# A change to a kernel

A Trainium2 kernel in raw Bass. Each change is traced through the code before it is run; then its result is given, and at the end why.

## The inputs

From the reference program:

~~~python
D_MODEL = 1024
BATCH = 1
SEQ = 512
DEPTH = 1
CHUNK = 64
N_LEFT_CHUNKS = 8
BAND = (N_LEFT_CHUNKS + 1) * CHUNK
A_HEADS = 8
A_HEAD_DIM = 64
A_WIDTH = A_HEADS * A_HEAD_DIM
REL_CLIP = 256
B_HEADS = 8
B_HEAD_DIM = 64
B_WIDTH = B_HEADS * B_HEAD_DIM
IDX_HEADS = 8
IDX_DIM = 32
TOPK_MAX = 256
Q_BLOCK = 128
ROPE_THETA = 500000.0
ROT_DIM_B = B_HEAD_DIM // 4
ROT_DIM_IDX = IDX_DIM // 4
EPS = 1e-6
NEG = -1e30
SPLIT_SIZES = (
    A_WIDTH, A_WIDTH, A_WIDTH, A_WIDTH,
    B_WIDTH, B_HEAD_DIM, B_HEAD_DIM, B_WIDTH,
    IDX_HEADS * IDX_DIM, IDX_DIM, IDX_HEADS,
    D_MODEL, D_MODEL,
)
IN_WIDTH = sum(SPLIT_SIZES)
DEPTH_2 = 2
N_MIXERS = 2
N_A_LAYERS = (DEPTH_2 + 1) // 2
N_B_LAYERS = DEPTH_2 // 2
HG_HEADS = 6
HG_KDIM = 128
HG_VDIM = 128
HG_CHUNK = 64
HG_F = HG_HEADS * HG_KDIM
HG_V = HG_HEADS * HG_VDIM
MLA_HEADS = 6
MLA_Q_LORA = 384
MLA_KV_LORA = 256
MLA_NOPE = 128
MLA_ROPE = 64
MLA_QK = MLA_NOPE + MLA_ROPE
MLA_VDIM = 128
ROPE_THETA_2 = 10000.0
MIX_W = 768
def setup_inputs(seed=0):
    out = dict(first_inputs(seed))
    for name, value in second_inputs(seed + 1).items():
        if name != "x":
            out[name + "_2"] = value
    return out
def setup_inputs(seed=0):
    import zlib
    import numpy as np
    out = dict(_drawn_inputs(seed))
    spreads = {}
    factors = {'norm_gain': 3.452,
     'b_merge': 8.0,
     'rel_bias': 5.569,
     'mix_norm_g_2': 3.402,
     'ffn_norm_g_2': 2.84,
     'mem_norm_g_2': 8.0,
     'mem_q_norm_g_2': 8.0,
     'mem_k_norm_g_2': 8.0,
     'conv_b_2': 2.913,
     'hg_lb_logits_2': 2.902,
     'hg_out_norm_g_2': 4.622,
     'mla_qa_norm_g_2': 8.0,
     'mla_kva_norm_g_2': 8.0,
     'mla_q_norm_g_2': 8.0,
     'mla_k_norm_g_2': 8.0}
    for name, (base, spread) in spreads.items():
        noise = np.random.default_rng([zlib.crc32(name.encode()), seed]).standard_normal(out[name].shape)
        drawn = base * np.exp(spread * noise) if base else spread * noise
        out[name] = __import__('jax').numpy.asarray(drawn.astype(out[name].dtype))
    for name, factor in factors.items():
        out[name] = (out[name] * factor).astype(out[name].dtype)
    return out
~~~

## The kernel

This version passes the check below. Parts that the changes do not touch are left out, as marked.

~~~python
from contextlib import ExitStack
import numpy as np
import concourse.bass as bass
from concourse import mybir
F32 = mybir.dt.float32
F32R = mybir.dt.float32r
I32 = mybir.dt.int32
I8 = mybir.dt.int8
ALU = mybir.AluOpType
ACT = mybir.ActivationFunctionType
P = 128
TOK = 512
NT = TOK // P
D = 1024
KD = D // P
# ... lines 16 to 21 left out
DH = 64
NHEAD = 8
IDXH = 8
IDXD = 32
MEM = 256
# ... lines 27 to 44 left out
        self.slabs, self.banks, self.kts, self.empties = slabs, banks, kts, empties
        self.done = slabs[-1] + 1
def plan_stream():
    jobs, emptied, n, u = {}, [], 0, 0
    count = {"act": 0, "dve": 0}
    def add(name, nslab, nbank, kts, who):
        nonlocal n, u
        jobs[name] = Job(list(range(n, n + nslab)), list(range(u, u + nbank)), kts, who)
        n += nslab
        u += nbank
# ... lines 55 to 62 stand in the diff
    for k in range(4):
        add(f"ka{k}", 1, 1, KD, "act")
    add("va", 4, NT, KD, "act")
# ... lines 66 to 111 left out
    for k in range(2):
        add(f"uv{k}", 1, NT, 2, "act")
    ffn(1)
# ... lines 115 to 121 stand in the diff
    for group, names, parts, m, nt in (("mk", [f"mk{l}{k}" for l in range(2) for k in range(2)], 1, 2, MEM // P),
                                       ("qm0", ["qm00", "qm01"], 1, 2, NT), ("ho", [f"ho{h}" for h in range(HG)], 1, 1, NT),
                                       ("cq", ["cq"], 3, 1, NT), ("ckv", ["ckv"], 2, 1, NT),
                                       ("qm1", ["qm10", "qm11"], 1, 2, NT), ("qn", [f"qn{h}" for h in range(MLH)], 2, 1, NT),
                                       ("kn", [f"kn{h}" for h in range(MLH)], 1, 1, NT)):
        groups[group] = (len(groups), names, m, nt)
# ... lines 128 to 134 left out
HEADS, GROUPS = plan_heads()
# ... lines 136 to 141 left out
def build(nc, stream, xt_in, memt_in, pars, convp, consts, rope_tabs, toep, masks8, resets, cz_in, pos_in, out):
    with ExitStack() as ctx:
        BASE = 16512
        KB = 1024
        def at(name, shape, kb, dt=F32):
            return nc.alloc_sbuf_tensor_at(name, shape, dt, offset=BASE + int(kb * KB))
        def bank(name):
            return ctx.enter_context(nc.psum_tensor(name, [P, TOK], F32))
        def sem(name):
            return ctx.enter_context(nc.semaphore(name))
# ... lines 152 to 157 left out
        CONST = at("CONST", [P, 7, P], 80)
        IDENT, ONES, BONES, ROTB, ROTI, ROTM, CHB = (CONST[:, i, :] for i in range(7))
# ... lines 160 to 164 left out
        PB = at("PB", [P, 3, TOK], 94)
        PT = at("PT", [P, 2, TOK], 100)
        SQ = at("SQ", [P, 2, TOK], 104)
        RS = at("RS", [P, TOK], 108)
        TMP = at("TMP", [P, 2, TOK], 110)
# ... lines 170 to 188 left out
        VB = at("VB", [P, NT, DH], A0 + 64)
        IW = at("IW", [P, NT, IDXH], A0 + 65)
# ... lines 191 to 199 left out
        MKT = [at(f"MKT{l}", [P, 2, MEM], A0 + 84 + 4 * l) for l in range(2)]
# ... lines 201 to 204 left out
        HB = at("HB", [P, HG, TOK], A0 + 16)
# ... lines 206 to 215 left out
        RESET = at("RESET", [P, TOK], A0 + 82)
# ... lines 217 to 238 left out
        DB = [bank(f"DB{i}") for i in range(4)]
        SC = [bank(f"SC{i}") for i in range(2)]
        TB = bank("TB")
        OB = bank("OB")
        RB = [TB, OB]
        RH = [RS, SB[:, 1, :]]
# ... lines 245 to 258 left out
        act_emptied = sem("act_emptied")
# ... lines 260 to 267 left out
        sq_done = sem("sq_done")
        ss_done = sem("ss_done")
        std_done = sem("std_done")
        rs_ready = sem("rs_ready")
        rs_spread = sem("rs_spread")
# ... lines 273 to 278 stand in the diff
        x_new = sem("x_new")
        rot_done = sem("rot_done")
# ... lines 281 to 291 left out
        o_out = sem("o_out")
# ... lines 293 to 296 left out
        hs_done = sem("hs_done")
# ... lines 298 to 317 left out
        arena_free = sem("arena_free")
        gain_done = sem("gain_done")
        cv_g = sem("cv_g")
# ... lines 321 to 326 stand in the diff
                    for e in range(2):
                        r = slice(DH * e, DH * e + DH)
                        w = P * (i + 1)
                        h = 2 * p + e
# ... lines 331 to 337 stand in the diff
                for i in range(NT):
                    for e in range(2):
                        r = slice(DH * e, DH * e + DH)
                        w = P * (i + 1)
                        off = {1: 0, 2: 256, 3: 640}.get(i, 0)
# ... lines 343 to 349 stand in the diff
            for p in range(2):
                for i in range(NT):
                    for e in range(2):
                        r = slice(DH * e, DH * e + DH)
                        h = 2 * p + e
# ... lines 355 to 361 stand in the diff
                r = slice(DH * (h % 2), DH * (h % 2) + DH)
                for i in range(NT):
                    w = P * (i + 1)
                    yield dict(qk=[(QN[:, h, P * i:P * i + P], KN[:, h, 0:w]),
# ... lines 366 to 372 stand in the diff
                         ("l", list(steps_l())), ("m1", list(steps_m(1)))):
            for s in it:
# ... lines 375 to 380 stand in the diff
        def _(sp):
            for j in range(RING):
                sp.dma_start(RAW[:, j, :], stream[j]).then_inc(raw_in[j], 16)
            with sp.Fori(1, NSLAB // RING) as it:
                for j in range(RING):
                    sp.wait_ge(lo_done, it * RING + (j - RING + 1))
                    sp.dma_start(RAW[:, j, :], stream[bass.ds(it * RING + j, 1)].rearrange("o p n -> (o p) n")
                                 ).then_inc(raw_in[j], 16)
            for m in range(KD):
                sp.wait_ge(dve_emptied, EMPTIED[JOBS[f"dn1{m}"].banks[0]][1])
# ... lines 391 to 393 left out
        def _(pool):
            def low(j, n):
                s = j % SPLIT
                pool.wait_ge(hi_done, n + 1)
                nc.gpsimd.tensor_tensor(WL[:, s, :], RAW[:, j, :], WH[:, s, :].bitcast(F32),
                                        ALU.subtract).then_inc(lo_done, 1)
# ... lines 400 to 436 left out
        def _(pe):
# ... lines 438 to 442 left out
            def feature_job(*args, **kw):
                for _ in feature_tiles(*args, **kw):
                    pass
# ... lines 446 to 463 left out
            def packed_job(name, operands):
# ... lines 465 to 468 left out
                for a, (hi, lo) in enumerate(operands):
                    wait_empty(job.banks[a])
# ... lines 471 to 478 left out
            def token_job(name, hi, lo, n, tiles=NT, xready=None):
                job = JOBS[name]
                per = job.kts // len(job.slabs)
                for j, sl in enumerate(job.slabs):
                    pe.wait_ge(lo_done, sl + 1)
                    s = sl % SPLIT
                    for kk in range(per):
                        k = j * per + kk
                        if xready is not None:
                            pe.wait_ge(xl_done, xready + k + 1)
                        for t in range(tiles):
                            if k == 0:
                                wait_empty(job.banks[t])
                            o = DB[job.banks[t] % 4][:, 0:n]
                            c, ts = slice(n * kk, n * kk + n), slice(P * t, P * t + P)
                            mm(o, hi(k)[:, ts], WH[:, s, c], start=(k == 0), stop=False)
                            mm(o, lo(k)[:, ts], WH[:, s, c], start=False, stop=False)
                            last = mm(o, hi(k)[:, ts], WL[:, s, c], start=False, stop=(k == job.kts - 1))
                    last.then_inc(slab_used, 1)
            def xh(k):
                return XH[:, k, :]
            def xl(k):
                return XL[:, k, :]
            def sum_cols(o, sq, mat, start=True, stop=True):
                m, nt = mat.shape[-1], sq.shape[-1] // P
                for t in range(nt):
                    last = mm(o[:, m * t:m * t + m], sq[:, P * t:P * t + P], mat, start=start and t == 0,
                              stop=stop and t == nt - 1)
                return last
            def spread(o, src):
                for t in range(src.shape[-1] // P):
# ... lines 510 to 526 stand in the diff
                        next(beside, None)
                    if k < n:
                        s = seg[k]
                        if s["g"] >= 2:
                            pe.wait_ge(bm_done, s["g"] - 1)
                        for a, (l, r) in enumerate(s["qk"]):
                            last = mm(SC[s["g"] % 2][:, 0:s["w"]], l, r, start=(a == 0), stop=(a == len(s["qk"]) - 1))
                        last.then_inc(qk_done, 1)
                    if 2 <= k < n + 2:
                        s = seg[k - 2]
                        if tb_read is not None and k == 2:
                            pe.wait_ge(*tb_read)
                        pe.wait_ge(nrm_done, s["g"] + 1)
                        if s["g"]:
                            pe.wait_ge(pt_done, s["g"])
                        for t in range(s["w"] // P):
                            last = nc.tensor.transpose(TB[:, P * t:P * t + P], PB[:, s["g"] % 3, P * t:P * t + P], IDENT)
                        last.then_inc(tr_done, 1)
# ... lines 545 to 552 stand in the diff
                        last.then_inc(pv_done, 1)
            def rotate(r, mat, src, ready):
                pe.wait_ge(*ready)
                if r >= 2:
                    pe.wait_ge(roped, r - 1 if r < 8 else r)
                mm(RB[r % 2 if r < 8 else 0][:, :], mat, src, start=True, stop=True).then_inc(rot_done, 1)
            def emptied(name):
                return act_emptied, EMPTIED[JOBS[name].banks[-1]][1]
            def head_sum(group, a, part=0):
                q0, names, m, nt = GROUPS[group]
                bank_, c0 = SUMS_AT[group]
                idxs = HEADS[names[a]][1]
                c = c0 + m * nt * a
                o, idx = bank_[:, c:c + m * nt], idxs[part]
                mat = BONES[:, 0:P:DH] if m == 2 else ONES[:, 0:1]
                sq = (TMP[:, a % 2, :] if group in ("qm0", "ho") else square_at(idx))[:, 0:P * nt]
                pe.wait_ge(hs_sq, idx + 1)
                if group == "kn":
                    if a == 0:
                        pe.wait_ge(kpe_sq, 1)
                    sum_cols(o, sq, mat, a == 0, False)
                    sum_cols(o, PB[:, 2, :], BONES[:, 0:1], False, a == MLH - 1).then_inc(hs_ss, 1)
                    return
                many = group == "qn"
                if many and part == 1:
                    mat = BONES[:, DH * (a % 2):DH * (a % 2) + 1]
                last = sum_cols(o, sq, mat, part == 0 and (a == 0 or not many),
                                part == len(idxs) - 1 and (a == MLH - 1 or not many))
                if not (many and part == 1 and a % 2 == 0):
                    last.then_inc(hs_ss, 1)
            def head_spread(name, bank_=None):
                q = HEADS[name][0]
                pe.wait_ge(hs_bc, q + 1)
                if q >= 2 and name[:2] != "ho":
                    pe.wait_ge(hs_done, q - 1)
                group = name[:2] if name[:2] in GROUPS else name[:3] if name[:3] in GROUPS else name
                n = P * GROUPS[group][3]
                src = HB[:, int(name[2]), :] if group == "ho" else (RS, RESET)[q % 2] if group == "qm0" else RH[q % 2]
                spread(bank_ if bank_ is not None else (SC[1], OB)[q % 2], src[:, 0:n]).then_inc(hs_rb, 1)
# ... lines 592 to 601 stand in the diff
            rotate(2, ROTI, IK[:, :], emptied("ik"))
            rotate(3, ROTB, KBT[:, :], emptied("kb"))
            feature_job("qa1", xh, xl)
# ... lines 605 to 618 left out
            for g in ("qb", "ga", "gb"):
                for k in range(4):
                    feature_job(f"{g}{k}", xh, xl)
            for k in range(KD):
                feature_job(f"za{k}", xh, xl)
                if k >= 4:
                    rotate(k, ROTB, QB[:, k - 4, :], emptied(f"qb{k - 4}"))
# ... lines 626 to 632 stand in the diff
                packed_job(f"pab{k}", [(lambda j: YAH[:, j, :], lambda j: YAL[:, j, :]),
                                       (lambda j: YBH[:, j, :], lambda j: YBL[:, j, :])])
            pe.drain().then_inc(arena_free, 1)
            pe.wait_ge(zb_used, KD)
            for k in range(KD):
                feature_job(f"o1_{k}", lambda j: MH[:, j, :], lambda j: ML[:, j, :])
# ... lines 639 to 645 left out
            for l in range(2):
                for k in range(2):
                    feature_job(f"mk{l}{k}", lambda j: XH[:, j, MEM * l:MEM * l + MEM],
                                lambda j: XL[:, j, MEM * l:MEM * l + MEM], n=MEM, xready=XLB[1] + KD * l)
# ... lines 650 to 666 stand in the diff
                token_job(f"hv{k}", xh, xl, 384)
            fill = ["qm00", "qm01"] + [f"hg{k}" for k in range(HG)]
            n = 0
            pe.wait_ge(*emptied("hv1"))
            for h in range(HG):
                for l in range(10):
# ... lines 673 to 676 left out
                    if h == HG - 1 and l in (4, 5):
                        pe.wait_ge(*emptied("hg4"))
# ... lines 679 to 698 left out
                    if l == 0:
                        beside = [feature_tiles(fill.pop(0), xh, xl) for _ in range(2 if h < 2 else 1)]
# ... lines 701 to 831 left out
            pe.wait_ge(hs_done, HEADS["kn5"][0] + 1)
            pe.wait_ge(*emptied("uv1"))
            attention(segments["l"])
            attention(segments["m1"])
            pe.wait_ge(o_out, 18)
            tail(1, lambda j: YH1[:, j, :], lambda j: YL1[:, j, :], 6)
        @block.scalar
        def _(act):
            A = nc.scalar.activation
            split_next = [0]
            def high(n, turn=0, turns=0):
# ... lines 843 to 845 left out
                A(WH[:, n % SPLIT, :], RAW[:, n % RING, :], ACT.Copy).then_inc(hi_done, 1)
# ... lines 847 to 850 left out
            def job_ready(name):
                split_past(name)
                act.wait_ge(slab_used, JOBS[name].done)
            def evac(name, dst, func=ACT.Copy, t=0, width=TOK, **kw):
# ... lines 855 to 867 stand in the diff
                for l, base in halves:
                    for k in range(KD):
                        if ni == 1 and k % 4 == 3:
                            split_past(f"o1_{2 + 2 * l + k // 4}")
                        act.wait_ge(xt_done, base + k + 1)
                        A(XH[:, k, n * l:n * l + n], TMP[:, k % 2, 0:n], ACT.Copy).then_inc(xh_done, 1)
            def head_square(idx, src, n=TOK):
                if idx >= QN0 + 4:
                    act.wait_ge(hs_ss, idx - 3)
                elif idx >= QN0:
                    act.wait_ge(hs_ss, QN0)
                elif idx >= 2:
                    act.wait_ge(hs_ss, idx - 1)
                A(square_at(idx)[:, 0:n], src, ACT.Square).then_inc(hs_sq, 1)
            def group_std(group, scale, eps):
                g, names, m, nt = GROUPS[group]
                act.wait_ge(hs_ss, HEADS[names[-1]][1][-1] + 1)
                if g >= 2:
                    act.wait_ge(hs_bc, HEADS[list(GROUPS.values())[g - 1][1][0]][0])
                bank_, c = SUMS_AT[group]
                n = m * nt * len(names)
                A(HR[:, g % 2, 0:n, 0], bank_[:, c:c + n], ACT.Sqrt, scale=scale,
                  bias=col("eps", eps)).then_inc(hs_std, len(names))
            def attention(seg, after=None):
                n = len(seg)
                for k in range(n + 2):
                    if k >= 2:
                        s = seg[k - 2]
                        g = s["g"]
                        act.wait_ge(tr_done, g + 1)
                        if g >= 2:
                            act.wait_ge(pv_done, g - 1)
                        A(PT[:, g % 2, 0:s["w"]], TB[:, 0:s["w"]], ACT.Copy).then_inc(pt_done, 1)
                    if k < n:
                        s = seg[k]
                        g = s["g"]
                        act.wait_ge(bm_done, g + 1)
                        if g >= 3:
                            act.wait_ge(tr_done, g - 2)
                        A(PB[:, g % 3, 0:s["w"]], SB[:, g % 2, 0:s["w"]], ACT.Exp, scale=-1.0,
                          bias=ST[:, g % 4:g % 4 + 1], accum_out=ST[:, 8 + g % 4:9 + g % 4]).then_inc(exp_done, 1)
                        if after is not None:
                            after(s)
# ... lines 911 to 922 left out
            A(LBC[:, 0:18], LBC[:, 0:18], ACT.Exp).then_inc(lb_e, 1)
            act.wait_ge(x_in, 16 * KD)
# ... lines 925 to 935 stand in the diff
            evac("qa0", QA[:, 0, :], scale=DH ** -0.5)
            evac("qa1", QA[:, 1, :], scale=DH ** -0.5)
            n = 0
            for i in range(1, NT):
                w = P * (i + 1)
                for h in range(IDXH):
# ... lines 942 to 944 left out
                    A(SB[:, n % 2, 0:w], SC[n % 2][:, 0:w], ACT.Relu).then_inc(irelu_done, 1)
# ... lines 946 to 963 left out
            def next_bias(s):
                if s["kind"] == "a" and s["last"] and s["grp"] < 2:
                    act.dma_start(TP[:, s["grp"], :, :], toep[s["grp"] + 2]).then_inc(toep_in[s["grp"]], 16)
# ... lines 967 to 972 left out
            act.wait_ge(arena_free, 1)
# ... lines 974 to 980 left out
            norm(1, lambda k: MRAW[:, k, :], lambda k: None, MEM, ((0, XTB[1]), (1, XTB[1] + KD)))
            split_past(f"o1_{KD - 1}")
            norm(2, None, None, halves=())
            for l in range(2):
                for k in range(2):
# ... lines 986 to 999 stand in the diff
                A(HK[:, k, :], b[:, :], ACT.Sigmoid, scale=-1.0).then_inc(act_emptied, 1)
            for k in range(HG):
                evac(f"hq{k}", HQ[:, k, :], ACT.Silu)
            act.wait_ge(lb_done, 1)
            for k in range(HG):
                act.wait_ge(act_emptied, EMPTIED[JOBS[f"hf{k}"].banks[0]][1])
                A(HB[:, k, :], HB[:, k, :], ACT.Ln, scale=LBC[:, 30 + k:31 + k], bias=LBC[:, 24 + k:25 + k]).then_inc(hf_ln, 1)
# ... lines 1007 to 1010 left out
            def head_out(h):
                act.wait_ge(ho_mm, h + 1)
                A(HQ[:, h, :], OB[:, :], ACT.Copy).then_inc(ho_out, 1)
                act.wait_ge(ho_out, h + 1)
                square(h + 2, HQ[:, h, :])
            def square(use, src):
                if use >= 2:
                    act.wait_ge(hs_ss, sq0 + use - 1)
                A(TMP[:, use % 2, :], src, ACT.Square).then_inc(hs_sq, 1)
            for h in range(HG):
                for l in range(7):
                    act.wait_ge(lv_e, 8 * h + l + 1)
                    A(SB[:, l % 2, :], SB[:, l % 2, :], ACT.Exp).then_inc(lv_x, 1)
# ... lines 1024 to 1026 left out
                A(SQ[:, h % 2, :], HB[:, h, :], ACT.Exp).then_inc(lv_x, 1)
                A(SB[:, 1, :], SB[:, 1, :], ACT.Exp).then_inc(lv_x, 1)
                if h == 0:
                    for k in range(2):
                        evac(f"qm0{k}", QM[:, k, :])
                    act.wait_ge(act_emptied, EMPTIED[JOBS["qm01"].banks[0]][1])
# ... lines 1033 to 1096 left out
            def evacuated(name, t=0):
                act.wait_ge(act_emptied, EMPTIED[JOBS[name].banks[t]][1])
# ... lines 1099 to 1108 left out
            A(PB[:, 2, :], KPE[:, :], ACT.Square).then_inc(kpe_sq, 1)
# ... lines 1110 to 1131 left out
        def _(dve):
            V = nc.vector
            chain = [0]
            def link(ins):
# ... lines 1136 to 1141 stand in the diff
                V.tensor_copy(RS[:, 0:n].rearrange("p (t n) -> p t n", n=P), NR[:, 0:nt, :].broadcast_to([P, nt, P])
# ... lines 1143 to 1150 stand in the diff
                    if a < len(srcs):
                        src, gain, _ = srcs[a]
                        if base + a >= 2:
                            dve.wait_ge(xl_done, base + a - 1)
                        V.scalar_tensor_tensor(TMP[:, a % 2, 0:n], src, gain, SC[1][:, 0:n], ALU.mult, ALU.mult).then_inc(xt_done, 1)
                    if a:
                        src, _, (k, c) = srcs[a - 1]
                        dve.wait_ge(xh_done, base + a)
                        V.tensor_tensor(XL[:, k, c], TMP[:, (a - 1) % 2, 0:n], XH[:, k, c].bitcast(F32),
                                        ALU.subtract).then_inc(xl_done, 1)
            def x_norm(ni, gain):
                norm(ni, [(X[:, k, :], col(gain, k), (k, slice(0, TOK))) for k in range(KD)])
            def split_out(hi, lo, src, signal=None):
                link(V.tensor_copy(hi, src))
                last = V.tensor_tensor(lo, src, hi.bitcast(F32), ALU.subtract)
                if signal is None:
                    link(last)
                else:
                    last.then_inc(signal, 1)
            def rope(r, x, cos, sin):
# ... lines 1171 to 1175 left out
                V.tensor_tensor(x, x, TMP[:, 0, :], ALU.add).then_inc(roped, 1)
            def add_to_x(name, k):
                j = JOBS[name]
                dve.wait_ge(slab_used, j.done)
                V.tensor_tensor(X[:, k, :], X[:, k, :], DB[j.banks[0] % 4][:, :], ALU.add).then_inc(dve_emptied, 1)
                dve.wait_ge(dve_emptied, EMPTIED[j.banks[0]][1])
                sq = PB[:, 2, :] if k == 0 else PB[:, 1, :]
# ... lines 1183 to 1189 stand in the diff
                n = m * nt * len(names)
                link(V.reciprocal(HR[:, g % 2, 0:n, 0], HR[:, g % 2, 0:n, 0]))
            def head_copy(group, a, dst=None):
                g, names, m, nt = GROUPS[group]
                q = HEADS[names[a]][0]
# ... lines 1195 to 1201 left out
            def head_root(name, n=TOK):
                q = HEADS[name][0]
                dve.wait_ge(hs_rb, q + 1)
# ... lines 1205 to 1220 stand in the diff
                    if k < n:
                        s = seg[k]
                        g = s["g"]
                        if s["kind"] == "a" and s["first"]:
                            dve.wait_ge(toep_in[s["grp"] % 2], 16 * (1 + s["grp"] // 2))
                        dve.wait_ge(qk_done, g + 1)
                        if g >= 2:
                            dve.wait_ge(exp_done, g - 1)
                        V.tensor_tensor_reduce(out=SB[:, g % 2, 0:s["w"]], in0=SC[g % 2][:, 0:s["w"]], in1=s["bias"],
                                               scale=-1.0, scalar=3.0e38, op0=ALU.add, op1=ALU.min,
                                               accum_out=ST[:, g % 4:g % 4 + 1]).then_inc(bm_done, 1)
                    if 1 <= k <= n:
                        s = seg[k - 1]
                        g = s["g"]
                        dve.wait_ge(exp_done, g + 1)
                        link(V.reciprocal(ST[:, 16 + g % 4:17 + g % 4], ST[:, 8 + g % 4:9 + g % 4]))
# ... lines 1237 to 1243 stand in the diff
            lg = [PAR[:, c0 + HG * j:c0 + HG * j + HG] for j in range(3)]
            mx, lb, om = LBC[:, 18:24], LBC[:, 24:30], LBC[:, 30:36]
# ... lines 1246 to 1249 left out
            V.tensor_tensor(LBC[:, 12:18], lg[2], mx, ALU.subtract).then_inc(lb_e, 1)
# ... lines 1251 to 1256 left out
            V.tensor_scalar(mx, om, float(P ** -0.5), None, ALU.mult).then_inc(lb_done, 1)
# ... lines 1258 to 1291 left out
            dve.wait_ge(o_out, 8)
            for k in range(KD):
                j = JOBS[f"pab{k}"]
                dve.wait_ge(slab_used, j.done)
                V.tensor_tensor(TMP[:, 0, :], DB[j.banks[0] % 4][:, :], ZA[:, k, :], ALU.mult).then_inc(dve_emptied, 1)
                dve.wait_ge(act_emptied, EMPTIED[JOBS[f"zb{k}"].banks[0]][1])
                V.tensor_tensor(TMP[:, 1, :], DB[j.banks[1] % 4][:, :], SQ[:, k % 2, :], ALU.mult).then_inc(dve_emptied, 1)
                dve.wait_ge(dve_emptied, EMPTIED[j.banks[1]][1])
# ... lines 1300 to 1304 left out
            norm(1, [(MRAW[:, k, :], col(f"mem{l}", k), (k, slice(MEM * l, MEM * l + MEM)))
                     for l in range(2) for k in range(KD)])
            for k in range(2, KD):
                add_to_x(f"o1_{k}", k)
            dve.wait_ge(std_done, 3)
# ... lines 1310 to 1316 stand in the diff
                for k in range(2):
                    if 2 * l + k < 3:
# ... lines 1319 to 1326 stand in the diff
                dve.wait_ge(hf_ln, k + 1)
                link(V.tensor_scalar(HK[:, k, :], HK[:, k, :], LBC[:, 18 + k:19 + k], None, ALU.mult))
                link(V.tensor_tensor_scan(HB[:, k, :], RESET[:, :], HB[:, k, :], 0.0, ALU.mult, ALU.add))
            V.drain().then_inc(decays_ready, 1)
            link(V.memset(PT[:, :, :], 0.0))
            link(V.tensor_copy(MSK[:, :, :], MSKI[:, :, :]))
            dve.wait_ge(act_emptied, EMPTIED[JOBS["hq5"].banks[0]][1])
            def query_norm(k):
                r = DB[(JOBS["hg5"].banks[0] + k + 1) % 4][:, :]
                dve.wait_ge(hs_rb, HEADS[f"qm0{k}"][0] + 1)
                V.scalar_tensor_tensor(QM[:, k, :], QM[:, k, :], col("mq0"), r, ALU.mult, ALU.mult).then_inc(hs_done, 1)
# ... lines 1338 to 1412 left out
            def tail(l, ni, gain):
# ... lines 1414 to 1420 left out
                V.drain().then_inc(cv_g, 2)
                with dve.Fori(0, FF // 2) as it:
                    for jj in range(2):
                        pair = it * 2 + (base + jj)
                        for e, dst in ((0, SB), (1, PB)):
# ... lines 1426 to 1428 left out
                            dve.wait_ge(cv_i, it * 4 + (2 * base + j + 1))
                            V.scalar_tensor_tensor(y[:, 1:TOK], u[:, 0:TOK - 1], w[:, 4 * e + 1:4 * e + 2], y[:, 1:TOK],
                                                   ALU.mult, ALU.add).then_inc(dve_chain, 1)
                            dve.wait_ge(dve_chain, it * 6 + (c0 + 3 * jj + e + 1))
                            V.scalar_tensor_tensor(y[:, 2:TOK], u[:, 0:TOK - 2], w[:, 4 * e:4 * e + 1], y[:, 2:TOK],
                                                   ALU.mult, ALU.add).then_inc(dve_emptied, 1)
                        dve.wait_ge(dve_emptied, it * 4 + (d0 + 2 * jj + 1))
                        dve.wait_ge(cv_s, pair + 1)
                        V.tensor_tensor(TMP[:, jj, :], PT[:, jj, :], PB[:, jj, :], ALU.mult).then_inc(cv_g, 1)
# ... lines 1438 to 1440 left out
                        V.tensor_copy(gh, TMP[:, jj, :]).then_inc(dve_chain, 1)
                        dve.wait_ge(dve_chain, it * 6 + (c0 + 3 * jj + 3))
                        V.tensor_tensor(gl, TMP[:, jj, :], gh.bitcast(F32), ALU.subtract).then_inc(g_done, 1)
# ... lines 1444 to 1447 left out
                with dve.Fori(0, KD // 4) as it:
                    for j in range(4):
                        dve.wait_ge(slab_used, it * 12 + (s0 + 3 * j + 3))
                        x = X[:, bass.ds(it * 4 + j, 1), :].rearrange("p o n -> p (o n)")
                        V.tensor_tensor(x, x, DB[(u0 + j) % 4][:, :], ALU.add).then_inc(dve_emptied, 1)
                        if l == 0:
                            dve.wait_ge(dve_emptied, it * 4 + EMPTIED[u0 + j][1])
                            V.tensor_tensor(PB[:, 1, :], x, x, ALU.mult).then_inc(dve_chain, 1)
                            dve.wait_ge(dve_chain, it * 8 + (c1 + 2 * j + 1))
                            V.tensor_tensor(PB[:, 2, :], PB[:, 2, :], PB[:, 1, :], ALU.add).then_inc(dve_chain, 1)
# ... lines 1458 to 1464 stand in the diff
            dve.wait_ge(pos_ready, 16)
            link(V.tensor_copy(PT[:, 0, :], POSI[:, :]))
            link(V.tensor_scalar(PT[:, 1, :], PT[:, 0, :], col("inv"), None, ALU.mult))
            ang = PT[:, 1, :]
            for i, (dst, quarter) in enumerate(((PB[:, 0, :], 0.0), (PB[:, 2, :], 0.25))):
# ... lines 1470 to 1482 left out
            dve.wait_ge(hs_done, HEADS["cq"][0] + 1)
# ... lines 1484 to 1489 left out
            dve.wait_ge(hs_done, HEADS["ckv"][0] + 1)
            dve.wait_ge(act_emptied, EMPTIED[JOBS["kpe"].banks[0]][1])
# ... lines 1492 to 1495 left out
            for k in range(2):
                r = head_root(f"qm1{k}")
                V.scalar_tensor_tensor(QM1[:, k, :], QM1[:, k, :], col("mq1"), r, ALU.mult, ALU.mult).then_inc(hs_done, 1)
# ... lines 1499 to 1503 left out
            for h in range(MLH):
# ... lines 1505 to 1508 left out
                V.scalar_tensor_tensor(QR[half, h // 2, :], QR[half, h // 2, :], col("qn", 1)[half], r[half], ALU.mult,
                                       ALU.mult).then_inc(hs_done, 1)
            dve.wait_ge(hs_done, HEADS["qn5"][0] + 1)
# ... lines 1512 to 1515 left out
            for h in range(MLH):
# ... lines 1517 to 1520 left out
                V.tensor_tensor(KR[half, h // 2, :], KPR[half, :], r[half], ALU.mult).then_inc(hs_done, 1)
# ... lines 1522 to 1524 left out
def host_layout(inputs):
# ... lines 1526 to 1529 left out
    qa, ka, va, ga, qb, kb, vb, gb, iq, ik, iw, za, zb = (w_in[:, o[i]:o[i + 1]] for i in range(13))
# ... lines 1531 to 1533 left out
    def feature(name, w):
        t = tiles(w)
        for a, n in enumerate(JOBS[name].slabs):
            part = t[:, 8 * a:8 * a + 8, :]
            stream[n, :, :part.shape[1] * P] = part.reshape(P, -1)
# ... lines 1539 to 1541 left out
    def token(name, w):
        t, slabs = tiles(w), JOBS[name].slabs
        per = t.shape[1] // len(slabs)
        for a, n in enumerate(slabs):
            part = t[:, per * a:per * a + per, :]
# ... lines 1547 to 1553 stand in the diff
    feature("kb", np.concatenate([kb] * 2, 1))
    for name, w in (("qa", qa), ("ka", ka), ("qb", qb), ("ga", ga), ("gb", gb)):
        for k in range(4):
            feature(f"{name}{k}", c(w, k))
    token("va", va)
# ... lines 1559 to 1658 left out
def kernel(**inputs):
# ... lines 1660 to 1663 left out
    for name, a in host_layout(inputs).items():
        a = np.ascontiguousarray(a)
        arrays[f"in_{name}_dram"] = a
        args.append(nc.dram_tensor(f"in_{name}_dram", a.shape, mybir.dt.from_np(a.dtype), kind="ExternalInput").ap())
# ... lines 1668 to 1672 left out
~~~

## The check

Each version is built for the chip and then run in the instruction-level simulator with its race detector on. The run must end, and the outputs must be finite and agree with the reference within bounds. A version can fail by a data race, a semaphore race, a deadlock, NaN or inf, wrong values, a read of memory that it has not written, or a refusal by the build. The simulator fills memory that was never written with NaN and refuses most reads of bytes that still belong to an earlier tile. The race detector takes semaphore waits and drains, with what follows from them, as order. Queue order serves between TensorE's matmuls and transposes, except in the row-tile case below; on another engine it does not order a compute instruction's write after an earlier compute instruction's read, whatever the distance. It also counts as data races, when nothing orders them, two engines on one PSUM bank and 32-partition quadrant, reads included; two matmuls from different row tiles of one tiling mode into one bank and quadrant; and two Pool instructions in which different Q7 cores both read or both write the same 16 partitions, the cores being counted from each operand's start partition. A wait on an engine's compute instruction covers its earlier compute instructions. Most reads of SBUF or PSUM bytes last written under another tensor's name are refused, padding included.

## Change 1, to the kernel above

~~~diff
--- before.py
+++ after.py
@@ -55,8 +55,7 @@
         for _ in range(nbank):
             count[who] += 1
             emptied.append((who, count[who]))
-    add("vbiw", 1, NT, KD, "act")
-    for k in ("iq0", "iq1", "ik", "kb"):
+    for k in ("vbiw", "iq0", "iq1", "ik", "kb"):
         add(k, 1, 1, KD, "act")
     for k in range(4):
         add(f"qa{k}", 1, 1, KD, "act")
@@ -115,7 +114,8 @@
     return jobs, emptied, n
 JOBS, EMPTIED, NSLAB = plan_stream()
 NSLAB = -(-(NSLAB + SPLIT) // RING) * RING
-SUMS = {0: 0, 1: KD, 2: 2 * KD, 3: 2 * KD + 1, 4: 3 * KD + 1, 5: 3 * KD + 2, 6: 3 * KD + 3}
+SQB = {0: 0, 1: KD, 3: 2 * KD}
+ACC = {0: 0, 1: KD - 1, 2: 2 * (KD - 1), 3: 2 * KD - 1, 4: 3 * KD - 2, 5: 3 * KD - 1, 6: 3 * KD}
 XLB = {0: 0, 1: KD, 3: 3 * KD, 4: 4 * KD, 5: 5 * KD, 6: 6 * KD}
 def plan_heads():
     plan, idx, groups = {}, 0, {}
@@ -273,6 +273,8 @@
         hs_bc = sem("hs_bc")
         hs_rb = sem("hs_rb")
         kpe_sq = sem("kpe_sq")
+        vb_turned = sem("vb_turned")
+        acc_done = sem("acc_done")
         xt_done = sem("xt_done")
         xh_done = sem("xh_done")
         xl_done = sem("xl_done")
@@ -321,6 +323,7 @@
         hg_silu = sem("hg_silu")
         reset_ready = sem("reset_ready")
         out_done = sem("out_done")
+        OUT2 = (OB, DB[3])
         def steps_a():
             for p in range(4):
                 for i in range(NT):
@@ -331,7 +334,7 @@
                         yield dict(qk=[(QA[r, p, P * i:P * i + P], KA[r, p, 0:w])], w=w,
                                    bias=TP[:, p % 2, e, TOK - w:TOK],
                                    v=[VA[:, s, DH * h:DH * h + DH] for s in range(i + 1)],
-                                   o=OB[r, P * i:P * i + P], first=(i == 0 and e == 0), last=(i == NT - 1 and e == 1),
+                                   bank=OUT2[p % 2], o=OUT2[p % 2][r, P * i:P * i + P], first=(i == 0 and e == 0), last=(i == NT - 1 and e == 1),
                                    kind="a", grp=p)
         def steps_b():
             for p in range(4):
@@ -343,7 +346,7 @@
                         yield dict(qk=[(QB[r, p, P * i:P * i + P], KBT[r, 0:w])], w=w,
                                    bias=CHB if i == 0 else MB[:, off:off + w],
                                    v=[VB[:, s, :] for s in range(i + 1)],
-                                   o=OB[r, P * i:P * i + P], first=(i == 0 and e == 0), last=(i == NT - 1 and e == 1),
+                                   bank=OUT2[p % 2], o=OUT2[p % 2][r, P * i:P * i + P], first=(i == 0 and e == 0), last=(i == NT - 1 and e == 1),
                                    kind="b", grp=p)
         def steps_m(l):
             q = QM if l == 0 else QM1
@@ -355,7 +358,7 @@
                         yield dict(qk=[(q[r, p, P * i:P * i + P], MKT[l][r, p, :])], w=MEM,
                                    bias=CZ[:, 0:MEM],
                                    v=[MVT[l][:, s, DH * h:DH * h + DH] for s in range(2)],
-                                   o=OB[r, P * i:P * i + P], first=(i == 0 and e == 0), last=(i == NT - 1 and e == 1),
+                                   bank=OB, o=OB[r, P * i:P * i + P], first=(i == 0 and e == 0), last=(i == NT - 1 and e == 1),
                                    kind=f"m{l}", grp=p)
         def steps_l():
             for h in range(MLH):
@@ -366,7 +369,7 @@
                                    (QR[r, h // 2, P * i:P * i + P], KR[r, h // 2, 0:w])], w=w,
                                bias=CZ[:, TOK - w:TOK],
                                v=[MV[:, s, P * h:P * h + P] for s in range(i + 1)],
-                               o=OB[:, P * i:P * i + P], first=(i == 0), last=(i == NT - 1),
+                               bank=OUT2[h % 2], o=OUT2[h % 2][:, P * i:P * i + P], first=(i == 0), last=(i == NT - 1),
                                kind="l", grp=h)
         segments, g, grp = {}, 0, 0
         for name, it in (("ab", list(steps_a()) + list(steps_b())), ("m0", list(steps_m(0))),
@@ -375,6 +378,9 @@
                 s["g"], s["group"] = g, grp
                 g += 1
                 grp += s["last"]
+            two, first_group = name in ("ab", "l"), it[0]["group"]
+            for s in it:
+                s["left"] = s["group"] - (two and s["group"] > first_group)
             segments[name] = it
         block = ctx.enter_context(nc.Block())
         @block.sync
@@ -510,17 +516,12 @@
                     last = mm(o[:, P * t:P * t + P], src[:, P * t:P * t + P], IDENT, start=True, stop=True)
                 return last
             def norm_sum(q, n=TOK):
-                if q in (2, 4, 5, 6):
-                    pe.wait_ge(sq_done, SUMS[q] + 1)
-                    sum_cols(SC[0], PB[:, 2, :], ONES[:, 0:1]).then_inc(ss_done, 1)
-                    return
-                for k in range(KD):
-                    pe.wait_ge(sq_done, SUMS[q] + k + 1)
-                    sum_cols(SC[0], SQ[:, k % 2, 0:n], ONES[:, 0:1], k == 0, k == KD - 1).then_inc(ss_done, 1)
+                pe.wait_ge(acc_done, ACC[q] + (KD - 1 if q in SQB else 1))
+                sum_cols(SC[0], PB[:, 0 if q in SQB else 2, 0:n], ONES[:, 0:1]).then_inc(ss_done, 1)
             def norm_spread(q, n=TOK):
                 pe.wait_ge(rs_ready, q + 1)
                 spread(SC[1], RS[:, 0:n]).then_inc(rs_spread, 1)
-            def attention(seg, tb_read=None, beside=None):
+            def attention(seg, tb_read=None, beside=None, bank_free=None):
                 n = len(seg)
                 for k in range(n + 3):
                     if beside is not None and k >= 3 and k % 2 == 1:
@@ -545,8 +546,10 @@
                     if 3 <= k < n + 3:
                         s = seg[k - 3]
                         pe.wait_ge(pt_done, s["g"] + 1)
-                        if s["first"] and s["group"]:
-                            pe.wait_ge(o_out, s["group"])
+                        if s["first"] and s["left"]:
+                            pe.wait_ge(o_out, s["left"])
+                        if s["first"] and k < 40 and bank_free is not None:
+                            pe.wait_ge(*bank_free)
                         nv = s["w"] // P
                         for t in range(nv):
                             last = mm(s["o"], s["v"][t], PT[:, s["g"] % 2, P * t:P * t + P], start=(t == 0), stop=(t == nv - 1))
@@ -592,10 +595,16 @@
             pe.wait_ge(consts_in, 16 * 4)
             norm_sum(0)
             norm_spread(0)
-            token_job("vbiw", xh, xl, 72, xready=0)
-            for k in ("iq0", "iq1", "ik", "kb"):
+            feature_job("vbiw", xh, xl, xready=0)
+            feature_job("iq0", xh, xl)
+            pe.wait_ge(*emptied("vbiw"))
+            for t in range(NT):
+                last = nc.tensor.transpose(TB[:, 128 * t:128 * t + 72], SQ[0:72, 1, P * t:P * t + P], IDENT[0:72, 0:72])
+            last.then_inc(vb_turned, 1)
+            for k in ("iq1", "ik", "kb"):
                 feature_job(k, xh, xl)
             pe.wait_ge(tabs_in, 16 * 4)
+            pe.wait_ge(vb_turned, 2)
             rotate(0, ROTI, IQ[:, 0, :], emptied("iq0"))
             rotate(1, ROTI, IQ[:, 1, :], emptied("iq1"))
             feature_job("qa0", xh, xl)
@@ -626,7 +635,7 @@
             pe.wait_ge(roped, 8)
             pe.wait_ge(irelu_done, n)
             pe.wait_ge(*emptied("va"))
-            attention(segments["ab"])
+            attention(segments["ab"], bank_free=emptied("za7"))
             pe.wait_ge(o_out, 8)
             for k in range(KD):
                 feature_job(f"zb{k}", xh, xl)
@@ -650,17 +659,16 @@
                 token_job(f"mv{l}", lambda j: XH[:, j, MEM * l:MEM * l + MEM],
                           lambda j: XL[:, j, MEM * l:MEM * l + MEM], MEM, tiles=2)
             pe.drain().then_inc(arena_free, 1)
-            for a in range(4):
-                head_sum("mk", a)
-            pe.wait_ge(x_new, KD)
-            for l in range(2):
-                for k in range(2):
-                    head_spread(f"mk{l}{k}")
             norm_sum(3)
-            pe.wait_ge(hs_done, 4)
             norm_spread(3)
             for k in range(HG):
                 feature_job(f"hf{k}", xh, xl, xready=XLB[3] if k == 0 else None)
+                if k == 0:
+                    for a in range(4):
+                        head_sum("mk", a)
+                if k == 1:
+                    for a in range(4):
+                        head_spread(f"mk{a // 2}{a % 2}")
             for k in range(HG):
                 feature_job(f"hq{k}", xh, xl)
             for k in range(2):
@@ -855,13 +863,12 @@
                 job_ready(name)
                 A(dst, DB[JOBS[name].banks[t] % 4][:, 0:width], func, **kw).then_inc(act_emptied, 1)
             def norm(ni, src, ready, n=TOK, halves=((0, 0),)):
-                sums = 1 if src is None else KD
                 for k in range(KD) if src is not None else ():
                     ready(k)
-                    if k >= 2:
-                        act.wait_ge(ss_done, SUMS[ni] + k - 1)
-                    A(SQ[:, k % 2, 0:n], src(k), ACT.Square).then_inc(sq_done, 1)
-                act.wait_ge(ss_done, SUMS[ni] + sums)
+                    if k >= 3:
+                        act.wait_ge(acc_done, ACC[ni] + k - 2)
+                    A(SQ[:, k % 2, 0:n] if k else PB[:, 0, 0:n], src(k), ACT.Square).then_inc(sq_done, 1)
+                act.wait_ge(ss_done, ni + 1)
                 if ni:
                     act.wait_ge(rs_ready, ni)
                 A(NR[:, 0:n // P, 0], SC[0][:, 0:n // P], ACT.Sqrt, scale=1.0 / D, bias=col("eps")).then_inc(std_done, 1)
@@ -925,11 +932,12 @@
             act.wait_ge(consts_in, 16 * 4)
             norm(0, lambda k: X[:, k, :], lambda k: None)
             job_ready("vbiw")
-            for t in range(NT):
-                b = DB[JOBS["vbiw"].banks[t] % 4]
-                A(VB[:, t, :], b[:, 0:DH], ACT.Copy)
-                A(IW[:, t, :], b[:, DH:DH + IDXH], ACT.Copy, scale=float(IDXH ** -0.5 * IDXD ** -0.5)).then_inc(act_emptied, 1)
+            A(SQ[0:72, 1, :], DB[JOBS["vbiw"].banks[0] % 4][0:72, :], ACT.Copy).then_inc(act_emptied, 1)
             evac("iq0", IQ[:, 0, :])
+            act.wait_ge(vb_turned, 1)
+            turned = TB[:, :].rearrange("p (t n) -> p t n", n=P)
+            A(IW[:, :, :], turned[:, :, DH:DH + IDXH], ACT.Copy, scale=float(IDXH ** -0.5 * IDXD ** -0.5))
+            A(VB[:, :, :], turned[:, :, 0:DH], ACT.Copy).then_inc(vb_turned, 1)
             evac("iq1", IQ[:, 1, :])
             evac("ik", IK[:, :])
             evac("kb", KBT[:, :])
@@ -986,14 +994,13 @@
                     evac(f"mk{l}{k}", MKT[l][:, k, :], width=MEM)
                 for t in range(2):
                     evac(f"mv{l}", MVT[l][:, t, :], t=t, width=MEM)
-            act.wait_ge(x_new, KD)
-            for l in range(2):
-                for k in range(2):
-                    act.wait_ge(act_emptied, EMPTIED[JOBS[f"mk{l}{k}"].banks[0]][1])
-                    head_square(HEADS[f"mk{l}{k}"][1][0], MKT[l][:, k, :], MEM)
-            group_std("mk", 1.0 / DH, 0)
             norm(3, lambda k: X[:, k, :], lambda k: act.wait_ge(x_new, k + 1), halves=((0, XTB[3]),))
             for k in range(HG):
+                if k == 1:
+                    for a in range(4):
+                        act.wait_ge(act_emptied, EMPTIED[JOBS["mv1"].banks[1]][1])
+                        head_square(HEADS[f"mk{a // 2}{a % 2}"][1][0], MKT[a // 2][:, a % 2, :], MEM)
+                    group_std("mk", 1.0 / DH, 0)
                 job_ready(f"hf{k}")
                 b = DB[JOBS[f"hf{k}"].banks[0] % 4]
                 A(HB[:, k, :], b[:, :], ACT.Sigmoid)
@@ -1136,6 +1143,11 @@
                 chain[0] += 1
                 ins.then_inc(dve_chain, 1)
                 dve.wait_ge(dve_chain, chain[0])
+            def add_square(ni, k, n=TOK):
+                dve.wait_ge(sq_done, SQB[ni] + k + 1)
+                if k > 1:
+                    dve.wait_ge(acc_done, ACC[ni] + k - 1)
+                V.tensor_tensor(PB[:, 0, 0:n], PB[:, 0, 0:n], SQ[:, k % 2, 0:n], ALU.add).then_inc(acc_done, 1)
             def norm_root(ni, n=TOK):
                 nt = n // P
                 link(V.reciprocal(NR[:, 0:nt, :], NR[:, 0:nt, :]))
@@ -1143,8 +1155,11 @@
                               ).then_inc(rs_ready, 1)
                 dve.wait_ge(rs_spread, ni + 1)
             def norm(ni, srcs):
+                n = srcs[0][0].shape[-1]
+                if ni in (0, 1):
+                    for k in range(1, KD):
+                        add_square(ni, k, n)
                 dve.wait_ge(std_done, ni + 1)
-                n = srcs[0][0].shape[-1]
                 norm_root(ni, n)
                 base = XTB[ni]
                 for a in range(len(srcs) + 1):
@@ -1183,7 +1198,7 @@
                 link(V.tensor_tensor(sq, X[:, k, :], X[:, k, :], ALU.mult))
                 if k:
                     last = V.tensor_tensor(PB[:, 2, :], PB[:, 2, :], sq, ALU.add)
-                    link(last) if k < KD - 1 else last.then_inc(sq_done, 1)
+                    link(last) if k < KD - 1 else last.then_inc(acc_done, 1)
             def group_roots(group):
                 g, names, m, nt = GROUPS[group]
                 dve.wait_ge(hs_std, HEADS[names[-1]][0] + 1)
@@ -1205,16 +1220,22 @@
                 return (SC[1], OB)[q % 2][:, 0:n]
             def group_out(s):
                 dve.wait_ge(pv_done, s["g"] + 1)
-                p = s["grp"]
+                p, src = s["grp"], s["bank"][:, :]
                 if s["kind"] in "ab":
                     gate, hi, lo = (GA, YAH, YAL) if s["kind"] == "a" else (GB, YBH, YBL)
-                    link(V.tensor_tensor(TMP[:, 0, :], OB[:, :], gate[:, p, :], ALU.mult))
-                    split_out(hi[:, p, :], lo[:, p, :], TMP[:, 0, :], o_out)
+                    t = p
+                    link(V.tensor_tensor(TMP[:, 0, :], src, gate[:, p, :], ALU.mult))
+                    src = TMP[:, 0, :]
+                    yield
                 else:
                     hi, lo, t = {"m0": (YH, YL, 6 + p), "m1": (YH1, YL1, 6 + p), "l": (YH1, YL1, p)}[s["kind"]]
-                    split_out(hi[:, t, :], lo[:, t, :], OB[:, :], o_out)
+                link(V.tensor_copy(hi[:, t, :], src))
+                yield
+                V.tensor_tensor(lo[:, t, :], src, hi[:, t, :].bitcast(F32), ALU.subtract).then_inc(o_out, 1)
+                if src is not s["bank"]:
+                    dve.wait_ge(o_out, s["group"] + 1)
             def attention(seg, beside=None):
-                n = len(seg)
+                n, leaving = len(seg), []
                 for k in range(n + 4):
                     for _ in range(2 if beside is not None and k >= 2 else 0):
                         next(beside, None)
@@ -1237,7 +1258,14 @@
                         V.tensor_scalar(PB[:, g % 3, 0:s["w"]], PB[:, g % 3, 0:s["w"]], ST[:, 16 + g % 4:17 + g % 4],
                                         None, ALU.mult).then_inc(nrm_done, 1)
                     if k >= 4 and seg[k - 4]["last"]:
-                        group_out(seg[k - 4])
+                        leaving.append(group_out(seg[k - 4]))
+                    while leaving and seg[0]["kind"][0] == "m" and next(leaving[0], "left") != "left":
+                        pass
+                    if leaving and next(leaving[0], "left") == "left":
+                        leaving.pop(0)
+                for group in leaving:
+                    for _ in group:
+                        pass
                 dve.wait_ge(tr_done, seg[-1]["g"] + 1)
             dve.wait_ge(consts_in, 16 * 4)
             c0 = COLS["lb"][0]
@@ -1310,7 +1338,11 @@
             norm_root(2)
             for k in range(KD):
                 V.scalar_tensor_tensor(X[:, k, :], X[:, k, :], col("final_gain", k), SC[1][:, :], ALU.mult, ALU.mult).then_inc(x_new, 1)
-            dve.wait_ge(x_new, KD)
+                if k >= 2:
+                    add_square(3, k - 1)
+            add_square(3, KD - 1)
+            dve.wait_ge(arena_free, 2)
+            x_norm(3, "mix0")
             group_roots("mk")
             head_copy("mk", 0)
             for l in range(2):
@@ -1319,8 +1351,6 @@
                         head_copy("mk", 2 * l + k + 1)
                     r = head_root(f"mk{l}{k}", MEM)
                     V.scalar_tensor_tensor(MKT[l][:, k, :], MKT[l][:, k, :], col(f"mk{l}"), r, ALU.mult, ALU.mult).then_inc(hs_done, 1)
-            dve.wait_ge(arena_free, 2)
-            x_norm(3, "mix0")
             dve.wait_ge(hg_in, 32)
             dve.wait_ge(lb_done, 1)
             for k in range(HG):
@@ -1458,7 +1488,7 @@
                             dve.wait_ge(dve_chain, it * 8 + (c1 + 2 * j + 2))
                 if l == 0:
                     chain[0] += 2 * KD
-                    V.drain().then_inc(sq_done, 1)
+                    V.drain().then_inc(acc_done, 1)
             tail(0, 4, "ffn0")
             x_norm(5, "mix1")
             ang, turns, arg = PB[:, 0, :], PB[:, 1, :], PB[:, 2, :]
@@ -1547,7 +1577,7 @@
             stream[n, :, :per * w.shape[1]] = part.reshape(P, -1)
     def c(w, k):
         return w[:, P * k:P * k + P]
-    token("vbiw", np.concatenate([vb, iw], 1))
+    feature("vbiw", np.concatenate([vb, iw, np.zeros((D, P - DH - IDXH), np.float32)], 1))
     feature("iq0", c(iq, 0))
     feature("iq1", c(iq, 1))
     feature("ik", np.concatenate([ik] * 4, 1))
~~~

### Trace

1. Inventory of the diff, in order.
- `plan_stream`: `vbiw` goes from `NT` banks to 1, so later bank numbers drop by 3. `SUMS` is replaced by `SQB` and `ACC`.
- New semaphores `vb_turned` and `acc_done`; new pair `OUT2 = (OB, DB[3])`.
- Steps gain `bank` and `left`; the a, b and l groups alternate banks.
- PE: `norm_sum` is one reduction over PB slot 0 or 2, and `attention` takes `bank_free`. `vbiw` becomes a feature job plus four transposes into TB; the mk head sums and spreads move among the hf jobs.
- ACT: `norm` squares into PB slot 0, then SQ; `vbiw` is evacuated to `SQ[0:72, 1, :]`, then TB to IW and VB; the mk squares move to hf `k == 1`.
- DVE: `add_square` is added, `group_out` becomes a generator, norm 3 precedes the mk work, and `sq_done` becomes `acc_done` in `add_to_x` and the tail.
- Host: `vbiw` is padded to 128 columns.

2. `vbiw` shapes. 64+8+56 = 128 columns, one slab of 8 x 128, one bank. `act_emptied` rises once, matching one planned entry. The feature output has 72 useful rows, tokens along the free dimension. Each transpose takes [72,128] with `IDENT[0:72, 0:72]` and fills TB columns 128t to 128t+71. ACT reads only `turned[:, :, 0:DH]` and `DH:DH + IDXH`, so no unwritten PSUM is read.

3. Is SQ slot 1 still being read when ACT copies into it? DVE reads it in `add_square(0, 7)`, giving `acc_done` 7. PE waits 0+7, then `ss_done` 1, and ACT waits `ss_done, ni + 1`. Closed. PE's transposes wait on `emptied("vbiw")`; ACT waits `vb_turned` 1 before anything later can reuse SQ.

4. Can the detour deadlock or race on TB? PE runs vbiw, iq0, waits the vbiw evacuation, transposes. ACT copies vbiw, evacuates iq0, waits 1, copies IW and VB, increments to 2. PE then does iq1, ik, kb and waits 2 before `rotate(0,...)` writes TB. No cycle, and the two increments are ordered. VB and IW consumers: PE attention waits `emptied("va")`, later on ACT. The indexer's reader of IW is in left-out lines; a reader of the relu results would follow ACT instructions later than the IW copy.

5. `ACC` arithmetic: 0, 7, 14, 15, 22, 23, 24. Increments are seven for norms 0, 1 and 3, one for the others; 7+7+1+7+1+1 gives 24 before norm 6. All come from DVE in program order. `sq_done` is now ACT only, 8 per norm: 0, 8, 16 agree with `SQB`.

6. The SQ ring. k=0 goes to PB slot 0, k=1 to SQ1, k=2 to SQ0, k=3 to SQ1. ACT at k=3 waits `acc_done >= ACC + 1`, the add that read SQ1; at k=7 it waits ACC+5, add 5. DVE's add k waits its own add k-1 through `ACC + k - 1`. At k=1 `sq_done >= SQB + 2` covers PB slot 0 too. PE waits for add 7. Every producer and consumer pair carries a semaphore.

7. Is PB slot 0 free at norm 1? Its last readers are attention transposes, followed by PE's `zb` and `pab` jobs and the `arena_free` drain ACT waits on. `add_to_x` uses slots 1 and 2 only. For norm 3, the earlier reader `norm_sum(1)` lies behind `ss_done` 2 on ACT.

8. Does norm 1 now deadlock against `add_to_x`? DVE runs `range(2, KD)` after `norm(1, ...)`, so o1_0 and o1_1 presumably come before it, in left-out lines. PE's `norm_sum(1)` is left out too, but it stands after `feature_job(f"o1_{k}"...)` begins. The old version already made ACT wait on that PE sum and DVE wait on ACT's std. The printed lines show no cycle.

9. Norm 3 by hand. DVE scales X0, X1, X2, then `add_square(3,1)` needs `sq_done` 18; ACT needs only `x_new` 2. ACT k=3 needs `x_new` 4 and `acc_done` 16; DVE gives 16, then X3, then waits 19 for k=2, already possible. The last add needs 24, gated by X7. ACT's mk and mv evacuations ahead of it do not depend on this DVE loop.

10. Removed `dve.wait_ge(x_new, KD)`: `x_norm(3)` reads X. It first waits `std_done` 4, which comes through `ss_done` from `acc_done` 22, an instruction after all eight scalings. PE's removed `x_new` wait is covered likewise, as `norm_sum(3)` waits 22.

11. SC[1] hand-over: `norm_spread(3)` writes it, DVE reads it in eight multiplies, then PE's mk spread overwrites it after hf0. hf0 takes `xready=XLB[3]`, so PE has seen all eight subtractions, which follow the multiplies. RS is rewritten by `head_copy` only after `rs_spread` 4.

12. Removed `pe.wait_ge(hs_done, 4)`. Who now orders DVE's last mk reads of SC[1] and OB before PE reuses them? The next reuse is the hg loop, whose lines are mostly left out. DVE builds its HB decays after the mk block, with `V.drain().then_inc(decays_ready, 1)`; PE work on decay products would follow that. The exact PE wait is not visible, so a small doubt remains.

13. mk interleave: after hf0 PE sums need `hs_sq`; ACT evacuates hf0, then at `k == 1` squares a=0,1, and waits `hs_ss` 1 and 2 for a=2,3, which PE supplies. `group_std` ends at 4. Only then is hf1 evacuated. PE's spreads after hf1 need DVE, which needs only `hs_std` and `hs_rb`. No cycle. `mv1` has two banks, so `banks[1]` exists; that wait covers all mk evacuations.

14. DB[3] in attention ab. Banks: vbiw 0, iq0 to kb 1-4, qa 5-8, ka 9-12, va 13-16, qb, ga, gb 17-28, za 29-36, assuming PE order is the plan's. DB[3] was last za6 (35); `emptied("za7")` covers it. Whether ACT empties za7 before its attention call lies in left-out lines; nothing printed defers it. Afterwards `pe.wait_ge(o_out, 8)` precedes zb. For l, PE waits `emptied("uv1")`, and the tail waits 18.

15. `left`: ab groups 0..7 give 0,0,1,2,...,6: group 2 on OB waits for group 0. l groups 10..15 give 10,10,11,...,14. m groups keep 8,9 and 16,17. Correct for two banks and one.

16. Generator progress. For l, group h first needs bank at PE k=4h+3; DVE starts leaving group h-2 at k=4h-1 and ends it at 4h. For a and b three turns in eight steps suffice. m drains in its `while` at k=11, when PE's QK 11 is already issued. `src is not s["bank"]` is always true, since `src` is a sliced object; the extra wait equals the group's own increment and is harmless. Each link runs where its instruction is created, so `chain` stays in order, and remnants drain after the loop.

17. Forecast. No printed access lacks an order. The riskiest new access is PE's PV into DB[3], closed by `bank_free=emptied("za7")` and the `left` waits. Residual risk lies in left-out users of the shifted banks and in the SC[1]/OB reuse of step 12, which would be a data race. A pass is the likelier result.

Verdict before the run: it passes the check (chance of passing: 77 in 100).

### Result

The version passed the check.

## Why change 1 passed

A near version deadlocked:

~~~text
DeadlockException: Deadlock detected!
simulate(): machine quiescent with 18 timeline(s) still parked — deadlock:
  Core 0: PE waits for DVE, DVE waits for PE.
  The program has branches, so an instruction said to be still to come may never run.
  Core 0: PE is stuck at I-4380 (Matmult, kernel.py:555): o_out (Sem143) is 8 and must be >= 9. DVE I-11039 (TensorTensor, kernel.py:1234) would add 1, but comes 5 instructions after I-11033, where DVE is stuck; 9 more instructions would add to it.
[cut]
~~~

From that version to this one:

~~~diff
--- before.py
+++ after.py
@@ -1260,4 +1260,6 @@
                     if k >= 4 and seg[k - 4]["last"]:
                         leaving.append(group_out(seg[k - 4]))
+                    while leaving and seg[0]["kind"][0] == "m" and next(leaving[0], "left") != "left":
+                        pass
                     if leaving and next(leaving[0], "left") == "left":
                         leaving.pop(0)
~~~

The m groups (`kind` m0, m1) are the tight place. `steps_m` keeps `bank=OB` for both groups of eight steps, so `left` is the full group number. The second m0 group, 9, makes PE execute `pe.wait_ge(o_out, s["left"])` with 9 at k = 3+8 = 11.

`group_out` is now a generator. DVE appends group 8 at its own k = 4+7 = 11. One turn there runs only `V.tensor_copy(hi[:, t, :], src)`; the subtraction carrying `.then_inc(o_out, 1)` needs a second turn. Left to k = 12, that turn comes behind `dve.wait_ge(qk_done, g + 1)` for step 12, which PE issues only at its k = 12. PE is still at k = 11, so each waits for the other.

The near version lacks the `while leaving and seg[0]["kind"][0] == "m"` loop, and its message fits: `o_out` "is 8 and must be >= 9", and the `TensorTensor` that would add 1 stands behind the point where DVE is stuck. That the stuck DVE instruction is step 12's score operation is likely; the message does not say so.

With the loop both turns run at k = 11, needing only step 7's PV (PE k = 10). The a, b and l groups alternate `OUT2`, and after a segment's first group `left` asks one group less. The rule, in-order queues with crossed waits, comes from the code and the message.

The trace in hindsight. The forecast was right. Step 16 decided it, with "m drains in its while at k=11, when PE's QK 11 is already issued"; it did not spell out that a second turn at k = 12 would meet PE held on `o_out` 9. Step 15's values recount: 0,0,1,...,6, then 8,9, then 10,10,...,14, then 16,17.

Steps 4, 8, 12 and 14 rested partly on left-out lines: the reader of IW, the order of o1_0 and o1_1 before norm 1, the reuse of SC[1] and OB after the mk spreads, and ACT emptying za7 before its attention call. The pass settles these for the checker in this version; no chip run is shown.

To carry over. When an epilogue that frees a PSUM bank is spread over later loop trips, find for each segment kind the trip in which the other engine waits for that bank, and check that the freeing increment is issued before the next wait on that engine; segments with one bank need their own count.
